# A change to a kernel

A Trainium2 kernel in Tile for eight cores. Each change is traced through the code before it is run; then its result is given, and at the end why.

## The inputs

From the reference program:

~~~python
D_MODEL = 1024
BATCH = 1
SEQ = 512
DEPTH = 1
CHUNK = 64
HEAD_DIM = 64
A_HEADS = 4
IDX_HEADS = 4
IDX_DIM = 64
TOPK_MAX = 256
A_QBLOCK = 64
B_HEADS = 4
B_PREV_CHUNKS = 8
B_REL_PAST = 256
B_REL_FUTURE = CHUNK - 1
B_REL_SIZE = B_REL_PAST + B_REL_FUTURE + 1
C_HEADS = 4
C_KV_HEADS = 2
WINDOW = 128
C_PREV_CHUNKS = WINDOW // CHUNK - 1
D_HEADS = 4
SB_QBLOCK = 128
T5_BUCKETS = 32
T5_MAX_DIST = 128
T5_HEADS = A_HEADS + C_HEADS
N_BRANCH = 4
BRANCH_WIDTH = 4 * HEAD_DIM
D_FF = -(-(8 * D_MODEL) // (3 * 256)) * 256
ALPHA = (2 * DEPTH) ** 0.25
BETA = (8 * DEPTH) ** -0.25
LN_EPS = 1e-5
NEG_INF = -1e30
IN_WIDTH = sum(IN_SIZES)
kernel_name = 'hybrid_chunk_streaming_block'
_drawn_inputs = setup_float32
def setup_float32(seed: int = 0) -> dict:
    key = jax.random.key(0)
    ks = jax.random.split(key, 14)
    def nrm(k, shape, scale):
        return jax.random.normal(k, shape, jnp.float32) * scale
    return {
        'x': nrm(ks[0], (BATCH, SEQ, D_MODEL), 1.0),
        'w_in': nrm(ks[1], (DEPTH, D_MODEL, IN_WIDTH), D_MODEL ** -0.5),
        'rel_bias_b': nrm(ks[2], (DEPTH, B_REL_SIZE, B_HEADS), 0.5),
        'sinks_c': nrm(ks[3], (DEPTH, C_HEADS), 1.0),
        'w_branch': nrm(ks[4], (DEPTH, N_BRANCH, BRANCH_WIDTH, D_MODEL), BETA * BRANCH_WIDTH ** -0.5),
        'w_out': nrm(ks[5], (DEPTH, D_MODEL, D_MODEL), BETA * D_MODEL ** -0.5),
        'ln_mix_g': 1.0 + nrm(ks[6], (DEPTH, D_MODEL), 0.02),
        'ln_mix_b': nrm(ks[7], (DEPTH, D_MODEL), 0.02),
        'w_ffn_in': nrm(ks[8], (DEPTH, D_MODEL, 2 * D_FF), D_MODEL ** -0.5),
        'w_ffn_out': nrm(ks[9], (DEPTH, D_FF, D_MODEL), BETA * D_FF ** -0.5),
        'ln_ffn_g': 1.0 + nrm(ks[10], (DEPTH, D_MODEL), 0.02),
        'ln_ffn_b': nrm(ks[11], (DEPTH, D_MODEL), 0.02),
        't5_table': nrm(ks[12], (T5_BUCKETS, T5_HEADS), 0.5),
    }
def setup_float32(seed=0):
    import zlib
    import numpy as np
    out = dict(_drawn_inputs(seed))
    spreads = {}
    factors = {'rel_bias_b': 5.977,
     'sinks_c': 22.656,
     'ln_mix_b': 2.751,
     'ln_ffn_g': 8.556,
     'ln_ffn_b': 8.278,
     't5_table': 3.354}
    for name, (base, spread) in spreads.items():
        noise = np.random.default_rng([zlib.crc32(name.encode()), seed]).standard_normal(out[name].shape)
        drawn = base * np.exp(spread * noise) if base else spread * noise
        out[name] = jnp.asarray(drawn.astype(out[name].dtype))
    for name, factor in factors.items():
        out[name] = (out[name] * factor).astype(out[name].dtype)
    return out
def setup_inputs():
    return {k: jnp.asarray(v).astype(jnp.bfloat16) for k, v in setup_float32(0).items()}
~~~

## The kernel

This version passes the check below.

~~~python
import math
import numpy as np
import ml_dtypes
from concourse import mybir
import concourse.bass as bass
from concourse.masks import make_identity
from concourse.kernels.custom_comms.mesh import (
    tile_mesh_allgather_device,
    tile_mesh_alltoall_device,
)
BF = mybir.dt.bfloat16
F = mybir.dt.float32
AF = mybir.ActivationFunctionType
OP = mybir.AluOpType
AX = mybir.AxisListType
ET = mybir.EngineType
G = [list(range(8))]
ALPHA = 2 ** 0.25
EPS = 1e-5
NEG = -1e30
ALLC = ("core_a", "core_b", "hbm")
def input_shard_spec():
    return {
        "x": (None, ALLC, None),
        "w_ffn_out": (None, ALLC, None),
    }
def _bucket(rel):
    n = np.abs(rel)
    large = 8 + (np.log(np.maximum(n, 1).astype(np.float32) / np.float32(8))
                 / np.float32(math.log(16.0)) * np.float32(8)).astype(np.int32)
    large = np.minimum(large, 15)
    return np.where(rel > 0, 16, 0) + np.where(n < 8, n, large)
def _tables():
    u = np.arange(1024)
    sel5 = np.zeros((32, 1024), np.float32)
    sel5[_bucket(np.clip(u - 511, -511, 511)), u] = 1
    k = np.arange(512)
    adm = np.zeros((8, 512), np.float32)
    cm = np.zeros((8, 128), np.float32)
    md = np.zeros((8, 128, 4, 64), np.float32)
    p = np.arange(128)
    for c in range(8):
        adm[c] = np.where(k < 64 * (c + 1), 0.0, NEG)
        for kt in range(4):
            md[c, :, kt, :] = np.where((kt * 128 + p)[:, None] < 64 * c + np.arange(64)[None, :], 0.0, NEG)
    cm[0, :64] = NEG
    sq = np.zeros((8, 128, 4, 64), np.float32)
    for c in range(8):
        for t in range(64):
            sq[c, 64 * (c % 2) + t, c // 2, t] = 0.125
    cst = np.zeros((5, 128, 128), np.float32)
    q = p % 64
    same = (q[:, None] == q[None, :])
    lo, hi = p < 64, p >= 64
    cst[0] = -1.0 * (p[:, None] >= p[None, :])
    cst[1] = same * lo[:, None] * NEG
    cst[2] = same * hi[:, None] * NEG
    cst[3] = same
    cst[4] = same & ~(lo[:, None] & hi[None, :])
    b = lambda a: np.ascontiguousarray(a.astype(ml_dtypes.bfloat16))
    return dict(sel5=b(sel5), adm=b(adm), cm=b(cm), md=b(md.reshape(8, 128, 256)), sq=b(sq.reshape(8, 128, 256)), cst=b(cst.transpose(1, 0, 2)))
def kernel(tc, ins, outs):
    nc = tc.nc
    x, w_in, wbr, wout = ins["x"], ins["w_in"], ins["w_branch"], ins["w_out"]
    wfi, wfo = ins["w_ffn_in"], ins["w_ffn_out"]
    out = outs[0]
    T = {n: nc.inline_tensor(a, name="tb_" + n) for n, a in _tables().items()}
    spid = nc.sync.partition_id()
    gpid = nc.gpsimd.partition_id()
    dma = nc.sync.dma_start
    mm, act, V_, P_, S_ = nc.tensor.matmul, nc.scalar.activation, nc.vector, nc.gpsimd, nc.scalar
    with tc.sbuf_pool(name="sb", bufs=1) as sb, tc.psum_pool(name="ps", bufs=8) as pp, \
            tc.tile_pool(name="dr", bufs=1, space=bass.MemoryType.DRAM) as dr, \
            tc.manual_schedule(engines={ET.PE, ET.Activation, ET.DVE, ET.Pool, ET.SP}):
        share = dict(og0="al0", og1="al1", x1_0="xT0", x1_1="xT1", zp="wg", sg0="rel", t2="th0", t1="th1")
        def st(shape, dt, name):
            return sb.tile(shape, dt, name=name, tag=share.get(name, name))
        def pt(shape, name, dt=F):
            return pp.tile(shape, dt, name=name, tag="ps")
        def wcols(t, c0, n):
            return t[0, :, bass.ds(c0, n)].rearrange("(k p) c -> p k c", p=128)
        def dep(a, b):
            tc.add_manual_dep(a.ins if hasattr(a, "ins") else a, (b.ins if hasattr(b, "ins") else b).name,
                              mybir.DependencyInfo(mybir.DependencyClass.Sync, mybir.DependencyReason.DATA), reason="dma order")
        class Exchange:
            def __init__(self, stream, shared):
                self.cm = tc.collective(replica_groups=G, shared_outs=shared, sems=len(shared), stream=stream)
                self.cc, self.i, self.n = self.cm.__enter__(), 0, len(shared)
            def send(self, o, i, rearrange=None):
                sem = self.cc.sems[self.i]
                pat = dict(rearrange=rearrange) if rearrange else dict(repeat="R p f -> S p R f")
                inc = self.cc.remote_dma_broadcast_einops(o, i, remote_sem=sem, **pat)
                self.cc.wait_inc(sem, inc, acquire=[o])
                self.i += 1
                if self.i == self.n:
                    self.cm.__exit__(None, None, None)
        wz = st([128, 512], BF, "wz")
        V_.memset(wz[:], 0.0)
        xc = st([128, 512], BF, "xc")
        for h in range(2):
            dma(out=xc[64 * h:64 * h + 64, :], in_=x[0, :, 512 * h:512 * h + 512])
        adma = nc.scalar.dma_start
        apid = nc.scalar.partition_id()
        wik = st([128, 8, 68], BF, "wik")
        dma(out=wik[:], in_=w_in[0, :, 1024:1092].rearrange("(k p) c -> p k c", p=128))
        wiq = st([128, 8, 256], BF, "wiq")
        dma(out=wiq[:], in_=w_in[0, :, 768:1024].rearrange("(k p) c -> p k c", p=128))
        lnr = st([128, 4, 512], BF, "lnr")
        V_.memset(lnr[:], 0.0)
        sel2 = st([128, 128], BF, "sel2")
        V_.memset(sel2[:], 0.0)
        V_.memset(sel2[0:1, 0:64], 1.0)
        V_.memset(sel2[32:33, 64:128], 1.0)
        adm2 = st([128, 256], BF, "adm2")
        for j in range(2):
            adma(out=adm2[64 * j:64 * j + 64, :],
                in_=T["adm"][bass.ds(apid, 1), 256 * j:256 * j + 256].broadcast_to([64, 256]))
        nc.scalar.preload_act_table_set("exp_and_others")
        sel5 = st([32, 1024], BF, "sel5")
        adma(out=sel5[:], in_=T["sel5"][:, :])
        t5 = st([32, 8], BF, "t5")
        adma(out=t5[:], in_=ins["t5_table"][:, :])
        rb = st([64, 5, 4], BF, "rb")
        adma(out=rb[:], in_=ins["rel_bias_b"][0, :, :].rearrange("(k p) c -> p k c", p=64))
        off4 = spid * 128 + 256 + 836 * ((spid + 6) // 8) + 512 * (spid // 4) + 256 * ((spid + 2) // 8)
        w4 = st([128, 8, 256], BF, "w4")
        def load_w4(hf):
            for g in range(2):
                i_ = dma(out=w4[:, 4 * hf:4 * hf + 4, 128 * g:128 * g + 128],
                         in_=w_in[0, 512 * hf:512 * hf + 512, bass.ds(off4 + 256 * g, 128)].rearrange("(k p) c -> p k c", p=128))
                if hf == 0 and g == 0:
                    dep(i_, i_ikc)
        xT = [st([128, 8, 4, 64], BF, f"xT{h}") for h in range(2)]
        xTf = [t[:].rearrange("p r k t -> p r (k t)") for t in xT]
        ikT = st([128, 8, 64], BF, "ikT")
        ident = st([128, 128], BF, "ident")
        make_identity(nc, ident[:])
        ex1 = Exchange("e1", [xTf[0], ikT[:], xTf[1]])
        iqz = st([128, 4, 64], BF, "iqz")
        P_.memset(iqz[:], 0.0)
        flip = st([128, 128], BF, "flip")
        P_.memset(flip[:], 0.0)
        P_.affine_select(out=flip[0:64, 0:64], in_=flip[0:64, 0:64], compare_op=OP.not_equal, fill=1.0, base=-63,
                         pattern=[[1, 64]], channel_multiplier=1)
        def warm(n, nm):
            p = pt([128, 512], "pwarm" + nm)
            for i in range(n):
                mm(p[:], lhsT=wz[:, 0:128], rhs=wz[:], start=True, stop=True)
        warm(4, "0")
        xcT = st([128, 8, 64], BF, "xcT")
        p = pt([128, 4, 2, 64], "pxT", BF)
        for k in range(4):
            nc.tensor.transpose(p[:, k, :, :].rearrange("p h t -> p (h t)"), xc[:, 128 * k:128 * k + 128], ident[:])
        V_.tensor_copy(xcT[:].rearrange("p (h k) t -> p k h t", h=2), p[:])
        V_.tensor_copy(flip[64:128, 64:128], flip[0:64, 0:64])
        ex1.send(xTf[0], xcT[:, 0:4, :].rearrange("p k t -> p (k t)"))
        pik = pt([128, 64], "pik")
        for k in range(8):
            for j in range(2):
                mm(pik[64 * j:64 * j + 64, :], lhsT=wik[:, k, 0:64], rhs=xcT[:, k, :], start=(k == 0), stop=(k == 7))
        ikc = st([128, 64], BF, "ikc")
        i_ikc = V_.tensor_copy(ikc[:], pik[:])
        ex1.send(ikT[:], ikc[:])
        ex1.send(xTf[1], xcT[:, 4:8, :].rearrange("p k t -> p (k t)"))
        al = [st([128, 8, 512], BF, f"al{m}") for m in range(2)]
        qr = st([96, 8, 64], BF, "qr")
        gT = st([128, 4, 8, 64], BF, "gT")
        gTx = gT[:].rearrange("p i (h m) t -> p (i h) m t", h=2)
        ex2 = Exchange("e2", [al[0][:], al[1][:], qr[:], gTx])
        admz = st([128, 512], BF, "admz")
        cmz = st([128, 128], BF, "cmz")
        ones = st([128, 128], BF, "ones")
        nones = st([128, 128], BF, "nones")
        ones1k = st([128, 128], BF, "ones1k")
        epst = st([128, 2], F, "epst")
        qz = {b: st([128, 2, 128], BF, "qz" + b) for b in "ABCD"}
        P_.memset(admz[:], 0.0)
        P_.memset(cmz[:], 0.0)
        P_.memset(nones[:], -1.0)
        P_.memset(ones[:], 1.0)
        P_.memset(ones1k[:], 1.0 / 1024)
        P_.memset(epst[:, 0:1], 0.0)
        P_.memset(epst[:, 1:2], EPS)
        for b in "DBCA":
            P_.memset(qz[b][:], 0.0)
        d1 = st([128, 128], BF, "d1")
        d2 = st([128, 128], BF, "d2")
        a_hi = float(np.float32(ml_dtypes.bfloat16(ALPHA)))
        a_lo = float(np.float32(ml_dtypes.bfloat16(ALPHA - a_hi)))
        P_.tensor_scalar(out=d1[:], in0=ident[:], scalar1=a_hi, scalar2=None, op0=OP.mult)
        P_.tensor_scalar(out=d2[:], in0=ident[:], scalar1=a_lo, scalar2=None, op0=OP.mult)
        warm(3, "00")
        piq = pt([128, 2, 64], "piq")
        for m in range(2):
            for k in range(8):
                mm(piq[:, m, :], lhsT=wiq[:, k, 128 * m:128 * m + 128], rhs=xcT[:, k, :], start=(k == 0), stop=(k == 7))
        for h2 in range(2):
            V_.tensor_copy(iqz[64 * h2:64 * h2 + 64, h2::2, :], piq[64 * h2:64 * h2 + 64, :, :])
        piw = pt([128, 4], "piw")
        for j in range(2):
            for k in range(8):
                mm(piw[64 * j:64 * j + 64, :], lhsT=xcT[:, k, :], rhs=wik[:, k, 64:68], start=(k == 0), stop=(k == 7))
        iw = st([128, 4], F, "iw")
        V_.tensor_copy(iw[:], piw[:])
        rel = st([128, 4, 256], F, "rel")
        S = st([128, 256], F, "S")
        for h in range(4):
            ps = pt([128, 256], f"psc{h}")
            for j in range(2):
                mm(ps[64 * j:64 * j + 64, :], lhsT=iqz[:, h, :], rhs=ikT[:, 4 * j:4 * j + 4, :], start=True, stop=True)
            act(out=rel[:, h, :], in_=ps[:], func=AF.Relu)
        for h in range(4):
            V_.scalar_tensor_tensor(out=S[:], in0=rel[:, h, :], scalar=iw[:, h:h + 1],
                                    in1=(adm2[:] if h == 0 else S[:]), op0=OP.mult, op1=OP.add)
        L = st([128, 128], F, "L")
        W = st([128, 256], F, "W")
        def topk(lo, hi):
            for it in range(lo, hi):
                V_.max(out=L[:, 8 * it:8 * it + 8], in_=(S if it == 0 else W)[:])
                if it < 15:
                    V_.match_replace(out=W[:], in_to_replace=L[:, 8 * it:8 * it + 8],
                                     in_values=(S if it == 0 else W)[:], imm_value=-3e38)
        ext5 = st([8, 1024], BF, "ext5")
        extb = st([4, 1024], BF, "extb")
        pe5 = [pt([8, 512], f"pe5{h}") for h in range(2)]
        for h in range(2):
            mm(pe5[h][:], lhsT=t5[:], rhs=sel5[:, 512 * h:512 * h + 512], start=True, stop=True)
        peb = pt([4, 320], "peb")
        for k in range(5):
            mm(peb[:, 256 - 64 * k:320 - 64 * k], lhsT=rb[:, k, :], rhs=flip[0:64, 0:64], start=True, stop=True)
        S_.copy(extb[:, 255:575], peb[:])
        S_.copy(ext5[:, 0:512], pe5[0][:])
        S_.copy(ext5[:, 512:1024], pe5[1][:])
        P_.tensor_copy(extb[:, 0:255], extb[:, 255:256].broadcast_to([4, 255]))
        P_.tensor_copy(extb[:, 575:1024], extb[:, 574:575].broadcast_to([4, 449]))
        wq = st([128, 8, 96], BF, "wq")
        load_w4(0)
        load_w4(1)
        for i, c0 in enumerate((0, 1092, 1860)):
            dma(out=wq[:, :, 32 * i:32 * i + 32], in_=wcols(w_in, spid * 32 + c0, 32))
        mneg = st([128, 4, 64], BF, "mneg")
        selq = st([128, 4, 64], BF, "selq")
        dma(out=selq[:], in_=T["sq"][bass.ds(spid, 1), :, :].rearrange("o p (k q) -> p (o k) q", k=4))
        dma(out=mneg[:], in_=T["md"][bass.ds(spid, 1), :, :].rearrange("o p (k q) -> p (o k) q", k=4))
        wg = st([128, 8, 512], BF, "wg")
        def load_wg(hf):
            return dma(out=wg[:, :, 256 * hf:256 * hf + 256], in_=wcols(w_in, spid * 512 + (3140 + 256 * hf), 256))
        load_wg(0)
        wb = st([128, 4, 2, 1024], BF, "wb")
        def load_wb(i):
            return dma(out=wb[:, i, :, :], in_=wbr[0, i, :, :].rearrange("(k p) c -> p k c", p=128))
        d5 = dr.tile([8, 1024], BF, name="d5")
        db = dr.tile([4, 1024], BF, name="db")
        dma(out=d5[:], in_=ext5[:])
        dma(out=db[:], in_=extb[:])
        dma(out=admz[0:1, :], in_=T["adm"][bass.ds(spid, 1), :])
        biA = st([128, 2, 512], BF, "biA")
        biB = st([128, 2, 512], BF, "biB")
        biC = st([128, 2, 128], BF, "biC")
        def load_bias(t, d, r0, u0, n):
            for h2 in range(2):
                a = d[r0 + h2:r0 + h2 + 1, u0:u0 + 8] if u0 is not None else d[r0 + h2:r0 + h2 + 1, bass.ds(448 - spid * 64, 8)]
                dma(out=t[64 * h2:64 * h2 + 64, :, :], in_=bass.AP(a.tensor, a.offset, [[1, 64], [2048, 2], [1, n]]))
        load_bias(biB, db, 0, None, 512)
        load_bias(biC, d5, 4, 384, 128)
        load_bias(biA, d5, 0, None, 512)
        dma(out=cmz[0:1, :], in_=T["cm"][bass.ds(spid, 1), :])
        snk = st([128, 2], BF, "snk")
        for h2 in range(2):
            dma(out=snk[64 * h2:64 * h2 + 64, :], in_=ins["sinks_c"][0:1, h2::2].broadcast_to([64, 2]))
        cst = st([128, 5, 128], BF, "cst")
        dma(out=cst[:], in_=T["cst"][:, :, :])
        ntri, ndup, m1, m2 = cst[:, 0, :], [cst[:, 1, :], cst[:, 2, :]], cst[:, 3, :], cst[:, 4, :]
        topk(0, 15)
        lnb = st([128, 4, 512], BF, "lnb")
        def ln_row(i):
            p = pt([128, 512], f"plnr{i}")
            mm(p[:], lhsT=sel2[:], rhs=lnr[:, i, :], start=True, stop=True)
            S_.copy(lnb[:, i, :], p[:])
        warm(2, "1")
        blk = [st([128, 512], BF, f"blk{m}") for m in range(2)]
        pb = [pt([128, 512], f"p4_{m}") for m in range(2)]
        for h in range(2):
            for k4 in range(4):
                k = 4 * h + k4
                mm(pb[0][:], lhsT=w4[:, k, 0:128], rhs=xT[h][:, :, k4, :], start=(k == 0), stop=(k == 7))
            for kt in range(4):
                for k4 in range(4):
                    k = 4 * h + k4
                    for j in range(2):
                        mm(pb[1][64 * j:64 * j + 64, 128 * kt:128 * kt + 128], lhsT=xT[h][:, 2 * kt + j, k4, :],
                           rhs=w4[:, k, 128:256], start=(k == 0 and kt == 0), stop=(k == 7 and kt == 3))
        S_.copy(blk[0][:], pb[0][:])
        ex2.send(al[0][:], blk[0][:])
        i_b1 = S_.copy(blk[1][:], pb[1][:])
        ex2.send(al[1][:], blk[1][:])
        pq = pt([96, 512], "pqq")
        for k in range(8):
            mm(pq[:], lhsT=wq[:, k, :], rhs=xT[k // 4][:, :, k % 4, :], start=(k == 0), stop=(k == 7))
        qs = st([96, 512], BF, "qs")
        S_.mul(qs[:], pq[:], 0.125)
        ex2.send(qr[:], qs[:].rearrange("p (s t) -> p s t", s=8), "R p S t -> S p R t")
        load_wg(1)
        i_ = load_wb(3)
        dep(i_, i_b1)
        for i in (1, 2, 0):
            load_wb(i)
        alf = [t[:].rearrange("p r t -> p (r t)") for t in al]
        def qz_D():
            p = pt([128, 2, 64], "pqD")
            for pr in range(2):
                for kt in range(4):
                    mm(p[:, pr, :], lhsT=al[1][:, 4 + pr, 128 * kt:128 * kt + 128], rhs=selq[:, kt, :],
                       start=(pr == 0 and kt == 0), stop=(pr == 1 and kt == 3))
            for h2 in range(2):
                S_.copy(qz["D"][64 * h2:64 * h2 + 64, :, 64 * h2:64 * h2 + 64], p[64 * h2:64 * h2 + 64, :, :])
        def qz_(b):
            bi = "ABC".index(b)
            for h2 in range(2):
                for hf in range(2):
                    r0 = 64 * h2 + 32 * hf
                    P_.tensor_copy(qz[b][r0:r0 + 32, :, 64 * h2:64 * h2 + 64], qr[32 * bi:32 * bi + 32, 2 * h2 + hf::4, :])
        kC = st([128, 2, 128], BF, "kC")
        vCT = st([128, 128], BF, "vCT")
        for kv in range(2):
            for h2 in range(2):
                P_.tensor_copy(kC[64 * h2:64 * h2 + 64, kv, :], alf[0][64 * kv:64 * kv + 64, bass.ds(gpid * 64 + (4 * 512 - 64), 128)])
        P_.tensor_copy(vCT[:], alf[0][:, bass.ds(gpid * 64 + (5 * 512 - 64), 128)])
        qz_("B")
        qz_("C")
        qz_("A")
        half = st([128, 128], F, "half")
        P_.tensor_scalar(out=half[:], in0=m1, scalar1=0.5, scalar2=None, op0=OP.mult)
        gt4 = st([128, 4, 512], BF, "gt4")
        th = [st([128, 512], F, f"th{i}") for i in range(2)]
        pg = {}
        def gate_mm(m, k0=0, k1=8):
            if k0 == 0:
                pg[m] = pt([128, 512], f"pg{m}")
            for k in range(k0, k1):
                mm(pg[m][:], lhsT=wg[:, k, 128 * m:128 * m + 128], rhs=xT[k // 4][:, :, k % 4, :], start=(k == 0), stop=(k == 7))
        def gate_act(m):
            act(out=th[m % 2][:], in_=pg[m][:], func=AF.Tanh, scale=0.5)
            if m < 2:
                return act(out=gt4[:, m, :], in_=th[m % 2][:], func=AF.Copy, scale=0.5, bias=0.5)
        def gate_fin(m, eng):
            return eng.tensor_scalar(out=gt4[:, m, :], in0=th[m % 2][:], scalar1=0.5, scalar2=0.5, op0=OP.mult, op1=OP.add)
        VC = st([128, 128], BF, "VC")
        oT = st([128, 4, 2, 64], BF, "oT")
        sp = [st([128, 4, 128], BF, f"sp{pr}") for pr in range(2)]
        aT = [st([128, 4, 128], BF, f"aT{pr}") for pr in range(2)]
        pD, plB, plA, pZ = {}, {}, {}, {}
        def d_z0(pr, nm, stop):
            p = pt([128, 4, 128], f"{nm}{pr}")
            mm(p[:].rearrange("p k (h q) -> p k h q", h=2), lhsT=ident[:],
               rhs=mneg[:].unsqueeze(2).broadcast_to([128, 4, 2, 64]), start=True, stop=False)
            for kt in range(4):
                mm(p[:, kt, :], lhsT=al[0][:, 6 + pr, 128 * kt:128 * kt + 128], rhs=qz["D"][:, pr, :], start=False,
                   stop=(stop and kt == 3))
            return p
        def b_logits(pr):
            plB[pr] = p = pt([128, 512], f"plB{pr}")
            mm(p[:], lhsT=flip[:], rhs=biB[:, pr, :], start=True, stop=False)
            mm(p[:], lhsT=ones[:], rhs=admz[:], start=False, stop=False)
            mm(p[:], lhsT=qz["B"][:, pr, :], rhs=al[0][:, 2 + pr, :], start=False, stop=True)
        def d_suf(pr):
            pD[pr] = p = d_z0(pr, "pD", False)
            for kt in range(4):
                for k3 in range(kt, 4):
                    mm(p[:, kt, :], lhsT=(ntri if k3 == kt else nones[:]), rhs=sp[pr][:, k3, :], start=False, stop=(kt == 3))
        for m in range(2):
            gate_mm(m)
            gate_act(m)
        def d_first(pr):
            pZ[pr] = d_z0(pr, "pZ", True)
            act(out=sp[pr][:], in_=pZ[pr][:], func=AF.Softplus)
        qz_D()
        d_first(0)
        topk(15, 16)
        L2 = st([64, 128], F, "L2")
        V_.tensor_scalar(out=L2[:], in0=L[64:128, :], scalar1=-1e29, scalar2=None, op0=OP.max)
        mx = st([64, 128], F, "mx")
        V_.tensor_tensor(out=mx[:], in0=L[0:64, :], in1=L2[:, ::-1], op=OP.max)
        thr = st([128, 1], F, "thr")
        V_.tensor_reduce(out=thr[0:64, :], in_=mx[:], axis=AX.X, op=OP.min)
        V_.tensor_copy(thr[64:128, :], thr[0:64, :])
        lt = st([128, 256], BF, "lt")
        eq = st([128, 256], BF, "eq")
        cnt = st([128, 2], F, "cnt")
        cntb = st([128, 2], BF, "cntb")
        V_.tensor_scalar(out=lt[:], in0=S[:], scalar1=thr[:], scalar2=0.0, op0=OP.is_lt, op1=OP.add, accum_out=cnt[:, 0:1])
        V_.tensor_scalar(out=eq[:], in0=S[:], scalar1=thr[:], scalar2=0.0, op0=OP.is_equal, op1=OP.add, accum_out=cnt[:, 1:2])
        V_.tensor_copy(cntb[:], cnt[:])
        d_first(1)
        nc.scalar.preload_act_table_set("exp_and_others")
        mxn, e = {}, {}
        rsm = {b: st([128, 2], F, "rsm" + b) for b in "ABC"}
        es = st([128, 2], F, "es")
        def rmax(p, nm, sink=None):
            m = st([128, 1], F, "mx" + nm)
            mxn[nm] = m[:]
            V_.tensor_reduce(out=m[:], in_=p, axis=AX.X, op=OP.max, negate=True)
            if sink is not None:
                V_.tensor_tensor(out=m[:], in0=m[:], in1=sink, op=OP.min)
        def expo(p, n, nm):
            e[nm] = st([128, n], BF, "e" + nm)
            act(out=e[nm][:], in_=p, func=AF.Exp, bias=mxn[nm], accum_out=rsm[nm[0]][:, int(nm[1]):int(nm[1]) + 1])
        def norm(b):
            if b == "C":
                V_.tensor_add(rsm[b][:], rsm[b][:], es[:])
            V_.reciprocal(rsm[b][:], rsm[b][:])
            for pr in range(2):
                V_.tensor_scalar(out=e[f"{b}{pr}"][:], in0=e[f"{b}{pr}"][:], scalar1=rsm[b][:, pr:pr + 1], scalar2=None, op0=OP.mult)
        nsnk = st([128, 2], F, "nsnk")
        V_.tensor_scalar(out=nsnk[:], in0=snk[:], scalar1=-1.0, scalar2=None, op0=OP.mult)
        b_logits(0)
        sc = st([128, 256], F, "sc")
        V_.tensor_tensor_scan(out=sc[:], data0=eq[:], data1=eq[:], initial=0.0, op0=OP.add, op1=OP.bypass)
        V_.tensor_tensor(out=sc[:], in0=sc[:], in1=eq[:], op=OP.mult)
        b_logits(1)
        pCl = pt([128, 2, 128], "plC")
        for pr in range(2):
            mm(pCl[:, pr, :], lhsT=flip[:], rhs=biC[:, pr, :], start=(pr == 0), stop=False)
            mm(pCl[:, pr, :], lhsT=ones[:], rhs=cmz[:], start=False, stop=False)
            mm(pCl[:, pr, :], lhsT=qz["C"][:, pr, :], rhs=kC[:, pr, :], start=False, stop=(pr == 1))
        for pr in range(2):
            plA[pr] = p = pt([128, 512], f"plA{pr}")
            mm(p[:], lhsT=flip[:], rhs=biA[:, pr, :], start=True, stop=False)
            mm(p[:], lhsT=qz["A"][:, pr, :], rhs=al[0][:, pr, :], start=False, stop=False)
        gate_mm(2, 0, 3)
        pc = pt([128, 1], "pcnt")
        mm(pc[:], lhsT=m1, rhs=cntb[:, 0:1], start=True, stop=False)
        mm(pc[:], lhsT=m2, rhs=cntb[:, 1:2], start=False, stop=True)
        lim = st([128, 1], F, "lim")
        V_.tensor_scalar(out=lim[:], in0=pc[:], scalar1=-384.0, scalar2=0.0, op0=OP.add, op1=OP.max)
        drop = st([128, 256], BF, "drop")
        V_.scalar_tensor_tensor(out=drop[:], in0=sc[:], scalar=lim[:], in1=lt[:], op0=OP.is_gt, op1=OP.add)
        gate_mm(2, 3, 8)
        gate_act(2)
        gate_fin(2, P_)
        rmax(plB[0][:], "B0")
        expo(plB[0][:], 512, "B0")
        rmax(plB[1][:], "B1")
        expo(plB[1][:], 512, "B1")
        mxC = st([128, 2], F, "mxC")
        V_.tensor_reduce(out=mxC[:], in_=pCl[:], axis=AX.X, op=OP.max, negate=True)
        V_.tensor_tensor(out=mxC[:], in0=mxC[:], in1=nsnk[:], op=OP.min)
        V_.tensor_tensor(out=es[:], in0=mxC[:], in1=nsnk[:], op=OP.subtract)
        for pr in range(2):
            mxn[f"C{pr}"] = mxC[:, pr:pr + 1]
        gate_mm(3, 0, 2)
        for pr in range(2):
            for j in range(2):
                mm(plA[pr][:, 256 * j:256 * j + 256], lhsT=ndup[j], rhs=drop[:], start=False, stop=(j == 1))
            rmax(plA[pr][:], f"A{pr}")
        gate_mm(3, 2, 8)
        gate_act(3)
        i_g3 = gate_fin(3, P_)
        ex2.send(gTx, gt4[:].rearrange("p m (s t) -> p m s t", s=8), "R p m S t -> S p R m t")
        for pr in range(2):
            expo(plA[pr][:], 512, f"A{pr}")
        for pr in range(2):
            d_suf(pr)
        act(out=aT[0][:], in_=pD[0][:], func=AF.Exp)
        for pr in range(2):
            expo(pCl[:, pr, :], 128, f"C{pr}")
        act(out=es[:], in_=es[:], func=AF.Exp)
        act(out=aT[1][:], in_=pD[1][:], func=AF.Exp)
        norm("B")
        norm("A")
        pVC = pt([128, 128], "pVC", BF)
        nc.tensor.transpose(pVC[:], vCT[:], ident[:])
        wo = st([128, 8, 1024], BF, "wo")
        for hf in range(4):
            i_ = dma(out=wo[:, 2 * hf:2 * hf + 2, :],
                     in_=wout[0, 256 * hf:256 * hf + 256, :].rearrange("(k p) c -> p k c", p=128))
            if hf == 0:
                for i, n in enumerate(("ln_mix_g", "ln_mix_b", "ln_ffn_g", "ln_ffn_b")):
                    for h in range(2):
                        dma(out=lnr[32 * h:32 * h + 1, i, :], in_=ins[n][:, 512 * h:512 * h + 512])
            if hf == 1:
                dep(i_, i_g3)
        wf1 = st([128, 2, 4, 736], BF, "wf1")
        wf2 = st([128, 3, 1024], BF, "wf2")
        def load_wf1(hf):
            for g in range(2):
                for h in range(2):
                    dma(out=wf1[:, hf, 2 * h:2 * h + 2, 384 * g:384 * g + 352],
                        in_=wfi[0, 512 * h + 256 * hf:512 * h + 256 * hf + 256, bass.ds(spid * 352 + 2816 * g, 352)]
                        .rearrange("(b p) c -> p b c", p=128))
            P_.tensor_copy(wf1[:, hf, :, 352:384], wf1[:, hf, :, 704:736])
        load_wf1(0)
        load_wf1(1)
        x1 = [st([128, 8, 2, 64], BF, f"x1_{h}") for h in range(4)]
        x1f = [t[:].rearrange("p r h t -> p r (h t)") for t in x1]
        ex3 = Exchange("e3", x1f)
        def branch_mm(i):
            p = pt([128, 8, 64], f"py{i}")
            for mt in range(8):
                for pr in range(2):
                    mm(p[:, mt, :], lhsT=wb[:, i, pr, 128 * mt:128 * mt + 128], rhs=oT[:, i, pr, :],
                       start=(pr == 0), stop=(pr == 1))
            return p
        yf = {i: st([128, 8, 64], BF, f"yf{i}") for i in (1, 2, 3)}
        ys = st([128, 8, 64], BF, "ys")
        eT = {}
        def tr_e(nm, n):
            p = pt([128, n // 128, 128], "pt" + nm, BF)
            for kt in range(n // 128):
                nc.tensor.transpose(p[:, kt, :], e[nm][:, 128 * kt:128 * kt + 128], ident[:])
            eT[nm] = st([128, n // 128, 128], BF, "eT" + nm)
            return p
        def pv(po, b, pr, src=None):
            for h2 in range(2):
                for kt in range(4):
                    mm(po[64 * h2:64 * h2 + 64, pr, :], lhsT=al[1][:, "AB?D".index(b) * 2 + pr, 128 * kt + 64 * h2:128 * kt + 64 * h2 + 64],
                       rhs=(eT[f"{b}{pr}"] if src is None else src)[:, kt, 64 * h2:64 * h2 + 64], start=(kt == 0), stop=(kt == 3))
        pB_ = [tr_e(f"B{pr}", 512) for pr in range(2)]
        pA_ = [tr_e(f"A{pr}", 512) for pr in range(2)]
        V_.tensor_copy(eT["B0"][:], pB_[0][:])
        S_.copy(eT["B1"][:], pB_[1][:])
        norm("C")
        V_.tensor_copy(eT["A0"][:], pA_[0][:])
        S_.copy(VC[:], pVC[:])
        poD = pt([128, 2, 64], "poD")
        for pr in range(2):
            pv(poD, "D", pr, aT[pr])
        V_.tensor_copy(oT[:, 3, :, :], poD[:])
        pc_ = [tr_e(f"C{pr}", 128) for pr in range(2)]
        for pr in range(2):
            V_.tensor_copy(eT[f"C{pr}"][:], pc_[pr][:])
        S_.copy(eT["A1"][:], pA_[1][:])
        poB = pt([128, 2, 64], "poB")
        for pr in range(2):
            pv(poB, "B", pr)
        V_.tensor_copy(oT[:, 1, :, :], poB[:])
        poC = pt([128, 2, 64], "poC")
        for pr in range(2):
            for h2 in range(2):
                mm(poC[64 * h2:64 * h2 + 64, pr, :], lhsT=VC[:, 64 * pr:64 * pr + 64],
                   rhs=eT[f"C{pr}"][:, 0, 64 * h2:64 * h2 + 64], start=True, stop=True)
        S_.copy(oT[:, 2, :, :], poC[:])
        py3 = branch_mm(3)
        V_.tensor_tensor(out=yf[3][:], in0=py3[:], in1=gT[:, 3, :, :], op=OP.mult)
        py1 = branch_mm(1)
        V_.tensor_tensor(out=yf[1][:], in0=py1[:], in1=gT[:, 1, :, :], op=OP.mult)
        V_.tensor_tensor(out=ys[:], in0=yf[3][:], in1=yf[1][:], op=OP.add)
        py2 = branch_mm(2)
        S_.copy(yf[2][:], py2[:])
        V_.tensor_tensor(out=yf[2][:], in0=yf[2][:], in1=gT[:, 2, :, :], op=OP.mult)
        V_.tensor_tensor(out=ys[:], in0=ys[:], in1=yf[2][:], op=OP.add)
        poA = pt([128, 2, 64], "poA")
        for pr in range(2):
            pv(poA, "A", pr)
        S_.copy(oT[:, 0, :, :], poA[:])
        nc.scalar.preload_act_table_set("sqrt_and_others")
        pz = pt([128, 512], "pzo")
        mm(pz[:], lhsT=d1[:], rhs=xc[:], start=True, stop=False)
        mm(pz[:], lhsT=d2[:], rhs=xc[:], start=False, stop=False)
        py0 = branch_mm(0)
        yf0 = st([128, 8, 64], BF, "yf0")
        yT = st([128, 8, 64], BF, "yT")
        for k0, k1 in ((0, 3), (3, 8)):
            V_.tensor_tensor(out=yf0[:, k0:k1, :], in0=py0[:, k0:k1, :], in1=gT[:, 0, k0:k1, :], op=OP.mult)
            V_.tensor_tensor(out=yT[:, k0:k1, :], in0=yf0[:, k0:k1, :], in1=ys[:, k0:k1, :], op=OP.add)
        ln_row(0)
        ln_row(1)
        for k in range(8):
            for h in range(2):
                mm(pz[64 * h:64 * h + 64, :], lhsT=yT[:, k, :], rhs=wo[:, k, 512 * h:512 * h + 512], start=False,
                   stop=(k == 7))
        def ln_stats(stats, n, nm):
            mv = st([128, 2], F, "mv" + nm)
            V_.bn_aggr(out=mv[:], in_=stats)
            pm = pt([128, 2], "pm" + nm)
            mm(pm[:], lhsT=half[:], rhs=mv[:], start=True, stop=True)
            if nm == "1":
                warm(6, "w3")
            av = st([128, 2], F, "av" + nm)
            V_.tensor_tensor(out=av[:], in0=pm[:], in1=epst[:], op=OP.add)
            var = st([128, 1], F, "var" + nm)
            act(out=var[:], in_=mv[:, 0:1], func=AF.Square, scale=-1.0, bias=av[:, 0:1])
            act(out=var[:], in_=var[:], func=AF.Sqrt, bias=av[:, 1:2])
            return av[:, 0:1], var
        ln_row(2)
        ln_row(3)
        bs1 = st([128, 6], F, "bs1")
        V_.bn_stats(out=bs1[:], in_=pz[:])
        mean, std = ln_stats(bs1[:], 1, "1")
        t1 = st([128, 512], F, "t1")
        rs1 = st([128, 1], F, "rs1")
        x1b = st([128, 512], BF, "x1b")
        for a in range(2):
            c = slice(256 * a, 256 * a + 256)
            V_.scalar_tensor_tensor(out=t1[:, c], in0=pz[:, c], scalar=mean, in1=lnb[:, 0, c], op0=OP.subtract, op1=OP.mult)
            if a == 0:
                V_.reciprocal(rs1[:], std[:])
            V_.scalar_tensor_tensor(out=x1b[:, c], in0=t1[:, c], scalar=rs1[:], in1=lnb[:, 1, c], op0=OP.mult, op1=OP.add)
            for b in range(2):
                c0 = 256 * a + 128 * b
                p = pt([128, 128], f"px1{a}{b}", BF)
                nc.tensor.transpose(p[:], x1b[:, c0:c0 + 128], ident[:])
                x1c = st([128, 128], BF, f"x1c{a}{b}")
                i_x1 = S_.copy(x1c[:], p[:])
                ex3.send(x1f[2 * a + b], x1c[:])
        warm(4, "w1")
        nc.scalar.preload_act_table_set("silu_and_others")
        i_ = dma(out=wf2[:, 0:2, :], in_=wfo[0, 0:256, :].rearrange("(k p) c -> p k c", p=128))
        dma(out=wf2[0:96, 2, :], in_=wfo[0, 256:352, :])
        dep(i_, i_x1)
        zrt = st([128, 4, 8, 2, 64], BF, "zr")
        zr = [zrt[:, q, :, :, :] for q in range(4)]
        ex4 = Exchange("e4", zr[:3] + [zr[3][:, :, h, :] for h in range(2)])
        x1l = st([128, 512], BF, "x1l")
        P_.tensor_scalar(out=t1[:], in0=t1[:], scalar1=rs1[:], scalar2=None, op0=OP.mult)
        P_.tensor_tensor(out=t1[:], in0=t1[:], in1=lnb[:, 1, :], op=OP.add)
        P_.tensor_tensor(out=x1l[:], in0=t1[:], in1=x1b[:], op=OP.subtract)
        hT = st([128, 3, 512], BF, "hT")
        MM = (128, 128, 96)
        c0 = {"x": 256, "y": 640, "g0": 0, "u0": 384, "g1": 128, "u1": 512}
        pf = {}
        for a in range(2):
            for n in ("x", "y", "g0", "u0", "g1", "u1"):
                if a == 0:
                    pf[n] = pt([128, 512], "pf" + n)
                for b in range(2):
                    for h in range(2):
                        first, last, rhs = a == 0 and b == 0, a == 1 and b == 1, x1[2 * a + b][:, :, h, :]
                        if n == "y":
                            mm(pf[n][64 * h:64 * h + 64, :], lhsT=wf1[:, a, 2 * h + b, 640:704], rhs=rhs, start=first, stop=last)
                        else:
                            mm(pf[n][:], lhsT=wf1[:, a, 2 * h + b, c0[n]:c0[n] + 128], rhs=rhs,
                               start=(first and h == 0), stop=(last and h == 1))
        ut = st([96, 512], F, "ut")
        sg = {m: st([128, 512], F, f"sg{m}") for m in (2, 0, 1)}
        act(out=sg[2][0:96, :], in_=pf["x"][0:96, :], func=AF.Silu)
        V_.tensor_copy(ut[64:96, :], pf["x"][96:128, :])
        V_.tensor_copy(ut[0:64, :], pf["y"][64:128, :])
        V_.tensor_tensor(out=ut[0:64, :], in0=pf["y"][0:64, :], in1=ut[0:64, :], op=OP.add)
        V_.tensor_tensor(out=hT[0:96, 2, :], in0=ut[:], in1=sg[2][0:96, :], op=OP.mult)
        for m in range(2):
            act(out=sg[m][:], in_=pf[f"g{m}"][:], func=AF.Silu)
            V_.tensor_tensor(out=hT[:, m, :], in0=pf[f"u{m}"][:], in1=sg[m][:], op=OP.mult)
        nc.scalar.preload_act_table_set("sqrt_and_others")
        po2 = {}
        def out_mm(mt, ms):
            if mt not in po2:
                po2[mt] = pt([128, 512], f"po2_{mt}")
            for m in ms:
                mm(po2[mt][:], lhsT=wf2[0:MM[m], m, 128 * mt:128 * mt + 128], rhs=hT[0:MM[m], m, :],
                   start=(m == 2), stop=(m == 1))
        out_mm(0, (2, 0))
        out_mm(4, (2, 0))
        out_mm(1, (2, 0))
        zpt = st([128, 4, 2, 512], BF, "zp")
        zp = [zpt[:, q, :, :] for q in range(4)]
        pz2 = {}
        for q in range(4):
            for h in range(2):
                mt = q + 4 * h
                out_mm(mt, (1,) if mt in (0, 4, 1) else (2, 0, 1))
                if h == 0:
                    S_.copy(zp[q][:, h, :], po2[mt][:])
                elif q < 3:
                    V_.tensor_copy(zp[q][:, h, :], po2[mt][:])
                else:
                    V_.tensor_copy(zp[q][:, h, 0:256], po2[mt][:, 0:256])
                    S_.copy(zp[q][:, h, 256:512], po2[mt][:, 256:512])
                if q == 3:
                    ex4.send(zr[q][:, :, h, :], zp[q][:, h, :].rearrange("p (s t) -> p s t", s=8), "R p S t -> S p R t")
            if q < 3:
                ex4.send(zr[q], zp[q].rearrange("p m (s t) -> p m s t", s=8), "R p m S t -> S p R m t")
        og = [st([128, 8, 256], BF, f"og{h}") for h in range(2)]
        ex5 = Exchange("e5", [og[0][:], og[1][:]])
        bs2 = st([128, 2, 6], F, "bs2")
        for q in range(4):
            a = q // 2
            if q % 2 == 0:
                pz2[a] = pt([128, 256], f"pz2{a}")
                mm(pz2[a][:], lhsT=d1[:], rhs=x1b[:, 256 * a:256 * a + 256], start=True, stop=False)
                mm(pz2[a][:], lhsT=d2[:], rhs=x1b[:, 256 * a:256 * a + 256], start=False, stop=False)
                mm(pz2[a][:], lhsT=d1[:], rhs=x1l[:, 256 * a:256 * a + 256], start=False, stop=False)
            o_ = pz2[a][:, 128 * (q % 2):128 * (q % 2) + 128]
            if q < 3:
                for r in range(8):
                    mm(o_, lhsT=zr[q][:, r, :, :], rhs=ident[:], start=False, stop=(q == 1 and r == 7))
            else:
                for h in range(2):
                    for r in range(8):
                        mm(o_[64 * h:64 * h + 64, :], lhsT=zr[q][:, r, h, :], rhs=ident[:], start=False, stop=(r == 7))
            if q % 2 == 1:
                V_.bn_stats(out=bs2[:, a, :], in_=pz2[a][:])
        mean, std = ln_stats(bs2[:], 2, "2")
        t2 = st([128, 512], F, "t2")
        rs2 = st([128, 1], F, "rs2")
        for a in range(2):
            ob = st([128, 256], BF, f"ob{a}")
            V_.scalar_tensor_tensor(out=t2[:, 256 * a:256 * a + 256], in0=pz2[a][:], scalar=mean, in1=lnb[:, 2, 256 * a:256 * a + 256],
                                    op0=OP.subtract, op1=OP.mult)
            if a == 0:
                V_.reciprocal(rs2[:], std[:])
            V_.scalar_tensor_tensor(out=ob[:], in0=t2[:, 256 * a:256 * a + 256], scalar=rs2[:], in1=lnb[:, 3, 256 * a:256 * a + 256],
                                    op0=OP.mult, op1=OP.add)
            ex5.send(og[a][:], ob[:])
            for h in range(2):
                c0 = 512 * h + 256 * a
                dma(out=out[0, :, c0:c0 + 256].rearrange("(r p) d -> p r d", p=64), in_=og[a][64 * h:64 * h + 64, :, :])
~~~

## The check

Each version is built for the chip and then run in the instruction-level simulator with its race detector on. The run must end, and the outputs must be finite and agree with the reference within bounds. A version can fail by a data race, a semaphore race, a deadlock, NaN or inf, wrong values, a read of memory that it has not written, or a refusal by the build. The simulator fills memory that was never written with NaN and refuses most reads of bytes that still belong to an earlier tile. Tile gives a tile its slot at its first write; tiles of one tag take their slots in the order in which the code first writes them, while other ready work may be reordered; a deadlock over slots is found when the kernel is built. The race detector takes semaphore waits and drains, with what follows from them, as order. Queue order serves between TensorE's matmuls and transposes, except in the row-tile case below; on another engine it does not order a compute instruction's write after an earlier compute instruction's read, whatever the distance. It also counts as data races, when nothing orders them, two engines on one PSUM bank and 32-partition quadrant, reads included; two matmuls from different row tiles of one tiling mode into one bank and quadrant; and two Pool instructions in which different Q7 cores both read or both write the same 16 partitions, the cores being counted from each operand's start partition. A wait on an engine's compute instruction covers its earlier compute instructions. Most reads of SBUF or PSUM bytes last written under another tensor's name are refused, padding included.

## Change 1, to the kernel above

~~~diff
--- before.py
+++ after.py
@@ -1,6 +1,7 @@
 import math
 import numpy as np
 import ml_dtypes
+from concourse.libnrt import PhysicalAddress, get_dma_mask_from_physical, logical_to_physical_core_id
 from concourse import mybir
 import concourse.bass as bass
 from concourse.masks import make_identity
@@ -19,6 +20,7 @@
 EPS = 1e-5
 NEG = -1e30
 ALLC = ("core_a", "core_b", "hbm")
+N_ARMS = 512
 def input_shard_spec():
     return {
         "x": (None, ALLC, None),
@@ -30,6 +32,12 @@
                  / np.float32(math.log(16.0)) * np.float32(8)).astype(np.int32)
     large = np.minimum(large, 15)
     return np.where(rel > 0, 16, 0) + np.where(n < 8, n, large)
+def _gather_route(arm):
+    rank = arm.logical % 8
+    phys = [logical_to_physical_core_id(arm.logical - rank + r, arm.node_id_4, trn_type="TRN2") for r in range(8)]
+    assert phys[rank] == arm.pa.phys
+    root = PhysicalAddress.from_phys(phys[0], node_id=arm.node_id_4)
+    return rank, phys, root, [get_dma_mask_from_physical(p, phys[0]) for p in phys]
 def _tables():
     u = np.arange(1024)
     sel5 = np.zeros((32, 1024), np.float32)
@@ -671,7 +679,9 @@
             if q < 3:
                 ex4.send(zr[q], zp[q].rearrange("p m (s t) -> p m s t", s=8), "R p m S t -> S p R m t")
         og = [st([128, 8, 256], BF, f"og{h}") for h in range(2)]
-        ex5 = Exchange("e5", [og[0][:], og[1][:]])
+        cm5 = tc.collective(replica_groups=G, shared_outs=[og[0][:], og[1][:]], sems=2, stream="e5")
+        cc5 = cm5.__enter__()
+        ob = [st([128, 256], BF, f"ob{a}") for a in range(2)]
         bs2 = st([128, 2, 6], F, "bs2")
         for q in range(4):
             a = q // 2
@@ -694,14 +704,22 @@
         t2 = st([128, 512], F, "t2")
         rs2 = st([128, 1], F, "rs2")
         for a in range(2):
-            ob = st([128, 256], BF, f"ob{a}")
             V_.scalar_tensor_tensor(out=t2[:, 256 * a:256 * a + 256], in0=pz2[a][:], scalar=mean, in1=lnb[:, 2, 256 * a:256 * a + 256],
                                     op0=OP.subtract, op1=OP.mult)
             if a == 0:
                 V_.reciprocal(rs2[:], std[:])
-            V_.scalar_tensor_tensor(out=ob[:], in0=t2[:, 256 * a:256 * a + 256], scalar=rs2[:], in1=lnb[:, 3, 256 * a:256 * a + 256],
+            V_.scalar_tensor_tensor(out=ob[a][:], in0=t2[:, 256 * a:256 * a + 256], scalar=rs2[:], in1=lnb[:, 3, 256 * a:256 * a + 256],
                                     op0=OP.mult, op1=OP.add)
-            ex5.send(og[a][:], ob[:])
+        for arm in tc.SwitchCoreId([ET.Pool], n=N_ARMS):
+            rank, phys, root, masks = _gather_route(arm)
+            for a in range(2):
+                cc5.remote_dma(og[a][:, rank, :], ob[a][:], remote_sem=cc5.sems[a], pid=root.pnc, routing_id=root.rid,
+                               dma_engine_mask=masks[rank])
+            if rank == 0:
+                for a in range(2):
+                    cc5.wait_inc(cc5.sems[a], sum(bin(m).count("1") for m in masks), acquire=[og[a][:]])
+        cm5.__exit__(None, None, None)
+        for a in range(2):
             for h in range(2):
                 c0 = 512 * h + 256 * a
                 dma(out=out[0, :, c0:c0 + 256].rearrange("(r p) d -> p r d", p=64), in_=og[a][64 * h:64 * h + 64, :, :])
~~~

### Trace

1. The diff, hunk by hunk.
 - Imports `PhysicalAddress`, `get_dma_mask_from_physical` and `logical_to_physical_core_id`; touches no memory.
 - `N_ARMS = 512`, the number of switch arms.
 - `_gather_route(arm)`: a host function giving the rank, eight physical ids, a root built from `phys[0]`, and eight engine masks.
 - `ex5 = Exchange(...)` becomes a bare `tc.collective` with the same two `shared_outs`, `sems=2` and stream `"e5"`; both `ob` tiles are declared before the loop.
 - `ob[a]` replaces `ob` in the last normalisation, and `ex5.send(og[a][:], ob[:])` goes. A Pool switch after the loop sends `ob[a]` to `og[a][:, rank, :]` at the root and waits only where `rank == 0`; then comes the exit, then a second loop with the output DMAs.

2. `ob` tiles. The names stay `ob0` and `ob1`, neither is in `share`, and the pool has `bufs=1`, so each keeps its own tag of 256 × 2 = 512 bytes per partition. First writes are still `a = 0`, then `a = 1`. Does anything read `ob[a]` early? The only reader is the `remote_dma`, which follows both writes in the trace, and the final `scalar_tensor_tensor` writes all 128 × 256 elements. No space is added and no stale `ob` byte is read.

3. Arithmetic. For `a = 0`, `t2[:, 0:256]` is written, then `rs2`, then `ob[0]`; for `a = 1`, columns 256 to 511 and `ob[1]`. Operands and PSUM tiles `pz2[0]`, `pz2[1]` are as before. The send after the loop delays the first half but alters no value.

4. Removed waits. `Exchange.send` issued a broadcast and then `self.cc.wait_inc(sem, inc, acquire=[o])`, on every core, once for each of the two semaphores. At the second send it called `__exit__`. Now `wait_inc` stands under `if rank == 0:`, and the exit is called directly. Cores 1 to 7 therefore have no e5 wait that acquires `og`.

5. Root's receive, run by hand. Each core r sends `ob[0]`, shape [128, 256], to `og[0][:, r, :]`, also [128, 256], with `remote_sem=cc5.sems[0]`; then `ob[1]` with `sems[1]`. With r = 0, 3, 7 the free ranges of `og[0]` are elements 0–255, 768–1023 and 1792–2047. Eight of these fill [128, 8, 256], or 4096 bytes per partition. The slices are disjoint, so the senders do not overwrite one another.

6. Root's semaphore count. Does the wait cover all eight arrivals? The threshold is `sum(bin(m).count("1") for m in masks)`, one increment per chosen engine per sender. The Trainium skill's DMA page says that each participating engine's last descriptor makes a strongly ordered +1 after its data. If `remote_dma` posts exactly the mask's bits, the full sum arrives only when all eight slices have landed. How the helper counts is outside the printed lines; no mismatch is shown. The two halves use different semaphores, so one cannot fill the other's count.

7. Root's order to the output. On rank 0 the two waits on Pool acquire `og[0][:]` and `og[1][:]`, and the SP DMAs are traced after the switch. Tile supplies the dependency from Pool to SP. All 128 partitions and all eight slices have been received there; this part closes for rank 0.

8. Routing. Does a sender on core 5 write its own `og`? The call carries `pid=root.pnc, routing_id=root.rid`, and root comes from `phys[0]` in every arm. So every arm names rank 0's memory, that of rank 0 itself included. With 512 arms and `arm.logical % 8`, ranks repeat, so exactly the arms with rank 0 contain the wait. The legality of the names imported from libnrt, and of a switch on Pool under the manual schedule, rests on code not printed.

9. Now cores 1 to 7. Who writes their `og`? Previously each core's send was `remote_dma_broadcast_einops` with `repeat="R p f -> S p R f"`, which placed every sender's slice in every receiver. The new call has one destination, rank 0. No other instruction names `og[h]` as an output. For rank 3, for example, it sends 2 × 64 KiB away and receives zero bytes.

10. Do those cores skip the output DMA? The final lines are
`for a in range(2):`, `for h in range(2):`, `dma(out=out[0, :, c0:c0 + 256]..., in_=og[a][64 * h:64 * h + 64, :, :])`.
They stand after the switch and outside `if rank == 0:`. `dma` is `nc.sync.dma_start`, and the switch covers `[ET.Pool]` only. So SP on all eight cores issues four reads, each of 64 partitions × 2048 elements, and cores 1 to 7 read tiles with no writer on that core.

11. What bytes lie there? `share` has `og0="al0", og1="al1"`, so the tiles take the slots of `al[0]` and `al[1]`, each [128, 8, 512] bf16 or 8192 bytes per partition. `og` takes 4096 of them. Exchange e2 wrote those bytes under the names `al0` and `al1`, and queries, keys and values were read from them. On ranks 1 to 7 nothing overwrites them before the final DMA. The check refuses most reads of bytes last written under another tensor's name, which is met directly here.

12. Could declaring `shared_outs` count as the write? It names the buffers that peers may fill; no printed line stores data into them, and entering or leaving a collective moves none of this payload. Even if the name check did not fire, the values would be attention projections rather than the result, harmless only if those cores' outputs were not compared. The read itself remains.

13. A race or deadlock first? No peer writes a non-root `og`, so no concurrent remote write meets the SP reads. Rank 0 waits on sends that each core issues after its own e4 work, and no non-root e5 wait exists that could hang. Neither is met earlier on the printed lines.

14. Weighing. The root's path is consistent as far as it is printed; the arm count and helper signatures leave some risk of a refusal at build. The certain fault, on every schedule, is that seven cores read `og` in the old `al` slots without any write to it. The forecast is a refused read of another tile's data at the first output DMA of a non-root core. The main uncertainty is whether receiving buffers are treated as owned by the collective and only the root's output is compared.

Verdict before the run: it reads memory that it has not written, or goes out of bounds (chance of passing: 24 in 100).

### Result

The version read memory that it had not written, or went out of bounds.

~~~text
concourse.bass_interp.WorkerFailure: Worker process crashed during simulation: 2 (exit code 1), 3 (exit code 1), 4 (exit code 1), 5 (exit code 1), 6 (exit code 1), 7 (exit code 1), 8 (exit code 1)
Worker 2 raised RuntimeError: Attempt to read data for sbuf tensor og0_1137 (id: 138) accessed memory that's potentially conflicting with
- al0_192 (line 85, id: 25)
(The other workers' errors are in this exception's `raised`, and on stderr.)
~~~

## Trying a fix

Steps 9 to 11 found this fault. Worker 2 and the six others are likely ranks 1 to 7; their unconditional output DMAs read `og0_1137` (id 138), whose slot holds `al0_192` (id 25). Only rank 0 receives data, so only its arm should store.

~~~diff
--- before.py
+++ after.py
@@ -711,5 +711,5 @@
             V_.scalar_tensor_tensor(out=ob[a][:], in0=t2[:, 256 * a:256 * a + 256], scalar=rs2[:], in1=lnb[:, 3, 256 * a:256 * a + 256],
                                     op0=OP.mult, op1=OP.add)
-        for arm in tc.SwitchCoreId([ET.Pool], n=N_ARMS):
+        for arm in tc.SwitchCoreId([ET.Pool, ET.SP], n=N_ARMS):
             rank, phys, root, masks = _gather_route(arm)
             for a in range(2):
@@ -719,7 +719,6 @@
                 for a in range(2):
                     cc5.wait_inc(cc5.sems[a], sum(bin(m).count("1") for m in masks), acquire=[og[a][:]])
+                    for h in range(2):
+                        c0 = 512 * h + 256 * a
+                        dma(out=out[0, :, c0:c0 + 256].rearrange("(r p) d -> p r d", p=64), in_=og[a][64 * h:64 * h + 64, :, :])
         cm5.__exit__(None, None, None)
-        for a in range(2):
-            for h in range(2):
-                c0 = 512 * h + 256 * a
-                dma(out=out[0, :, c0:c0 + 256].rearrange("(r p) d -> p r d", p=64), in_=og[a][64 * h:64 * h + 64, :, :])
~~~

Cores 1 to 7 no longer read `og`. On rank 0 the four SP stores follow the announced counts in the same arm and still precede the exit, as the first pair did before change 1. No space is added. The risks are a two-engine switch with DMAs in its arms, a wrong count at the root that the first fault hid, and a comparison that also covers the outputs of the other cores. Chance of passing: 58 in 100.

The patched version passed the check.

The pass confirms that stores at the root alone suffice for the check, and that DMAs in a switch over Pool and SP build and run; the patched version was not run on a chip. The patch cures the fault and keeps the gather, giving up the stores of cores 1 to 7. The widened switch and the moved stores were tested only together.

## Why change 1 failed

The check refuses most reads of bytes last written under another tensor's name. Before the change, the broadcast's `repeat="R p f -> S p R f"` protected these lines: it filled `og` on every core, so the unconditional stores had data everywhere.

On a chip (not run) those seven cores would copy old `al0` and `al1` bytes into `out`. Whether that harms depends on whether their `out` is used or shared, which the code does not show.

The trace in hindsight. The forecast was right; steps 9 to 11 decided it. Step 4, "Cores 1 to 7 therefore have no e5 wait that acquires `og`", and step 13, "no non-root e5 wait exists", are false: the join pads the other arms up to the largest count, so reads after the switch wait there too. The padding meets that wait, so step 13's conclusion that nothing hangs there still holds. Step 7, "the two waits on Pool", is false: `wait_inc` by default executes nothing on Pool, and the later reads of `og` wait for the count. None of this supplies data, so the cause stands. Step 6 left the helper's counting open and step 8 the imported names; the patched version's pass shows no fault in either. The result settles step 14's doubt about ownership: receiving buffers are not taken as written by the collective. The patched version's pass shows that the check does not need stores from cores 1 to 7.

To carry over. When a broadcast becomes a gather to one root, check every later reader of the receive buffer on the other cores: a wait counted for them brings no bytes, and a reused slot still holds the earlier tile.
